# A change to a kernel

A Trainium2 kernel in Tile. Each change is traced through the code before it is run; then its result is given, and at the end why.

## The inputs

From the reference program:

~~~python
D_MODEL = 2048
BATCH = 1
SEQ = 256
DEPTH = 2
N_A = DEPTH // 2
N_B = DEPTH - N_A
POOL_WINDOWS = (2, 4, 8, 16)
N_POOL_GROUPS = len(POOL_WINDOWS)
POOL_GROUP_DIM = D_MODEL // N_POOL_GROUPS
QK_NOPE_DIM = 128
QK_ROPE_DIM = 64
V_HEAD_DIM = 128
N_HEADS = D_MODEL // V_HEAD_DIM
KV_LORA_RANK = D_MODEL // 4
Q_LORA_RANK = ((1536 * D_MODEL // 7168 + 127) // 128) * 128
Q_HEAD_DIM = QK_NOPE_DIM + QK_ROPE_DIM
SM_SCALE = Q_HEAD_DIM ** -0.5
ROPE_THETA = 10000.0
Q_BLOCK = 128
FFN_DIM = ((8 * D_MODEL // 3 + 255) // 256) * 256
N_MOD = 6
EPS = 1e-6
kernel_name = "yoco_pool_mla_adaln_trunk"
_drawn_inputs = setup_inputs
def setup_inputs(seed: int = 0) -> dict:
    key = jax.random.key(seed)
    ks = jax.random.split(key, 32)
    f32 = jnp.float32
    def nrm(k, shape, std):
        return jax.random.normal(k, shape, f32) * std
    def gain(k, shape):
        return 1.0 + 0.02 * jax.random.normal(k, shape, f32)
    D, F, H = D_MODEL, FFN_DIM, N_HEADS
    positions = (jax.random.randint(ks[2], (BATCH, 1), 0, 1024, dtype=jnp.int32)
                 + jnp.arange(SEQ, dtype=jnp.int32)[None, :])
    return {
        "x": nrm(ks[0], (BATCH, SEQ, D), 1.0),
        "c": nrm(ks[1], (BATCH, D), 1.0),
        "positions": positions,
        "mod_w": nrm(ks[3], (DEPTH, D, N_MOD * D), 0.5 * D ** -0.5),
        "mod_b": nrm(ks[4], (DEPTH, N_MOD * D), 0.02),
        "norm_mix": gain(ks[5], (DEPTH, D)),
        "norm_ffn": gain(ks[6], (DEPTH, D)),
        "pool_w": nrm(ks[7], (N_A, N_POOL_GROUPS, POOL_GROUP_DIM, POOL_GROUP_DIM), POOL_GROUP_DIM ** -0.5),
        "pool_scale": gain(ks[8], (N_A, D)),
        "kv_mod_w": nrm(ks[9], (D, 2 * D), 0.5 * D ** -0.5),
        "kv_mod_b": nrm(ks[10], (2 * D,), 0.02),
        "kv_in_norm": gain(ks[11], (D,)),
        "w_dkv": nrm(ks[12], (D, KV_LORA_RANK), D ** -0.5),
        "kv_norm": gain(ks[13], (KV_LORA_RANK,)),
        "w_uk": nrm(ks[14], (KV_LORA_RANK, H * QK_NOPE_DIM), KV_LORA_RANK ** -0.5),
        "w_uv": nrm(ks[15], (KV_LORA_RANK, H * V_HEAD_DIM), KV_LORA_RANK ** -0.5),
        "w_kr": nrm(ks[16], (D, QK_ROPE_DIM), D ** -0.5),
        "w_dq": nrm(ks[17], (N_B, D, Q_LORA_RANK), D ** -0.5),
        "q_norm": gain(ks[18], (N_B, Q_LORA_RANK)),
        "w_uq": nrm(ks[19], (N_B, Q_LORA_RANK, H * Q_HEAD_DIM), Q_LORA_RANK ** -0.5),
        "w_o": nrm(ks[20], (N_B, H * V_HEAD_DIM, D), (H * V_HEAD_DIM) ** -0.5),
        "ffn_gate": nrm(ks[21], (DEPTH, D, F), D ** -0.5),
        "ffn_up": nrm(ks[22], (DEPTH, D, F), D ** -0.5),
        "ffn_down": nrm(ks[23], (DEPTH, F, D), F ** -0.5),
        "final_norm": gain(ks[24], (D,)),
    }
def setup_inputs(seed=0):
    import zlib
    import numpy as np
    out = dict(_drawn_inputs(seed))
    spreads = {}
    factors = {'norm_mix': 8.0,
     'norm_ffn': 6.677,
     'pool_scale': 8.0,
     'kv_mod_b': 8.0,
     'kv_in_norm': 26.648,
     'kv_norm': 33.003,
     'q_norm': 26.88,
     'final_norm': 8.107}
    for name, (base, spread) in spreads.items():
        noise = np.random.default_rng([zlib.crc32(name.encode()), seed]).standard_normal(out[name].shape)
        drawn = base * np.exp(spread * noise) if base else spread * noise
        out[name] = __import__('jax').numpy.asarray(drawn.astype(out[name].dtype))
    for name, factor in factors.items():
        out[name] = (out[name] * factor).astype(out[name].dtype)
    return out
~~~

## The kernel

This version passes the check below.

~~~python
from contextlib import ExitStack, nullcontext
import numpy as np
import concourse.bass as bass
import concourse.tile as tile
from concourse import mybir
from concourse._compat import with_exitstack
F32 = mybir.dt.float32
F32R = mybir.dt.float32r
I32 = mybir.dt.int32
AF = mybir.ActivationFunctionType
ALU = mybir.AluOpType
AX = mybir.AxisListType
P = 128
T = 256
NT = T // P
D = 2048
KD = D // P
CH = 512
ND = D // CH
F = 5632
NF = F // CH
H = 16
NOPE = 128
ROPE = 64
HALF = ROPE // 2
QH = NOPE + ROPE
LORA = 512
KL = LORA // P
SCALE = QH ** -0.5
EPS = 1e-6
WINDOWS = (2, 4, 8, 16)
NEG = -1e30
MAGIC = 12582912.0
C_ID = 0
C_MASK = C_ID + P
C_SWAP = C_MASK + P
C_FREQ = C_SWAP + P
C_SIGN = C_FREQ + 1
C_END = C_SIGN + 1
BAND_W = T + P
FFN_STEPS = "p0 p1 t0 p2 t1 p3 t2 p4 p5 d0 t3 t4 p6 t5 d1 p7 t6 p8 t7 p9 t8 d2 p10 t9 t10 d3".split()
BEGUN = 5
GM_PE = (3, 8, KD - 2, KD - 1)
R_FFN0, R_MLA, R_FFN1 = 0.8, 0.6, 1.0
R_G0, R_G1 = 0, 0
LATE, MLA_LATE = 2, 16
V_C, V_NM, V_NF, V_KVIN, V_KVN, V_QN, V_END = 0, 16, 48, 80, 96, 100, 104
def shape_constants():
    con = np.zeros((P, C_END), np.float32)
    con[:, C_ID:C_ID + P] = np.eye(P, dtype=np.float32)
    q = np.arange(P)
    con[:, C_MASK:C_MASK + P] = np.where(q[None, :] <= q[:, None], 0.0, NEG)
    con[q, C_SWAP + (q ^ HALF)] = 1.0
    freq = (10000.0 ** (-np.arange(0, ROPE, 2, dtype=np.float64) / ROPE)).astype(np.float32)
    con[:, C_FREQ] = freq[q % HALF]
    con[:, C_SIGN] = np.where(q % ROPE < HALF, -1.0, 1.0)
    band = np.zeros((P, len(WINDOWS), BAND_W), np.float32)
    t = np.arange(T)
    for g, w in enumerate(WINDOWS):
        lag = t[None, :] - t[:, None]
        cnt = np.minimum(t + 1, w).astype(np.float32)
        full = np.where((lag >= 0) & (lag < w), np.float32(1.0) / cnt[None, :], np.float32(0.0))
        full = (full - np.eye(T, dtype=np.float32)).astype(np.float32)
        band[:, g, :T] = full[:P]
        band[:, g, T:] = full[P:, P:]
    return con, band.reshape(P, -1)
@with_exitstack
def tile_trunk(ctx: ExitStack, tc: tile.TileContext, a: dict, out: bass.AP):
    nc = tc.nc
    sync, act, dve, pe, pool = nc.sync, nc.scalar, nc.vector, nc.tensor, nc.gpsimd
    const = ctx.enter_context(tc.tile_pool(name="const", bufs=1))
    work = ctx.enter_context(tc.tile_pool(name="work", bufs=1))
    psum = ctx.enter_context(tc.tile_pool(name="psum", bufs=8, space=bass.MemoryType.PSUM))
    n_names = [0]
    def nm(s):
        n_names[0] += 1
        return f"{s}_{n_names[0]}"
    def raw_t(shape, dt=F32):
        return work.tile(shape, dt, tag="raw", bufs=6, name=nm("raw"))
    def hl_t(shape, dt=F32R):
        return work.tile(shape, dt, tag="hl", bufs=6, name=nm("hl"))
    def act_t(shape, dt=F32R):
        return work.tile(shape, dt, tag="act", bufs=8, name=nm("act"))
    def t2k(shape, dt=F32):
        return work.tile(shape, dt, tag="t2k", bufs=7, name=nm("t2k"))
    def small(shape, dt=F32, bufs=4):
        return work.tile(shape, dt, tag="sm", bufs=bufs, name=nm("sm"))
    def ps_t():
        return psum.tile([P, CH], F32, tag="ps", name=nm("ps"))
    con = const.tile([P, C_END], F32, name="con")
    sync.dma_start(con, a["con"])
    ident = con[:, C_ID:C_ID + P]
    mask = con[:, C_MASK:C_MASK + P]
    swap = con[:, C_SWAP:C_SWAP + P]
    ones = const.tile([P, P], F32, name="ones")
    pool.memset(ones, 1.0)
    mhalf = const.tile([P, NT], F32, name="mhalf")
    pool.memset(mhalf, -0.5)
    vrows = t2k([V_END, P])
    sync.dma_start(vrows[V_C:V_C + 16], a["c"].rearrange("b (r q) -> (b r) q", q=P))
    sync.dma_start(vrows[V_NM:V_NM + 32], a["norm_mix"].rearrange("l (r q) -> (l r) q", q=P))
    sync.dma_start(vrows[V_NF:V_NF + 32], a["norm_ffn"].rearrange("l (r q) -> (l r) q", q=P))
    sync.dma_start(vrows[V_KVIN:V_KVIN + 16], a["kv_in_norm"].rearrange("(r q) -> r q", q=P))
    sync.dma_start(vrows[V_KVN:V_KVN + 4], a["kv_norm"].rearrange("(r q) -> r q", q=P))
    sync.dma_start(vrows[V_QN:V_QN + 4], a["q_norm"].rearrange("l (r q) -> (l r) q", q=P))
    vps = ps_t()
    pe.transpose(vps[:, :V_END], vrows, ident[:V_END, :V_END])
    vcol = const.tile([P, V_END], F32, name="vcol")
    dve.tensor_copy(vcol, vps[:, :V_END])
    s_col = const.tile([P, KD], F32, name="s_col")
    act.activation(s_col, vcol[:, V_C:V_C + KD], AF.Silu)
    x = const.tile([P, NT, D], F32, name="x")
    cols = const.tile([P, 10, KD], F32, name="cols")
    class Part:
        def __init__(self, w, b, done):
            self.w, self.b, self.done, self.kt = w, b, done, 0
        def unit(self):
            if self.kt == 0:
                self.acc = work.tile([P, D], F32, tag="acc", bufs=2, name=nm("acc"))
                pool.memset(self.acc, 0.0)
                sync.dma_start(self.acc[0:1, :], self.b)
            r = raw_t([P, D])
            sync.dma_start(r, self.w[self.kt * P:(self.kt + 1) * P, :])
            self.add(r)
            self.kt += 1
            if self.kt == KD:
                self.done(self.acc)
        def add(self, r):
            dve.scalar_tensor_tensor(out=self.acc, in0=r, scalar=s_col[:, self.kt:self.kt + 1],
                                     in1=self.acc, op0=ALU.mult, op1=ALU.add)
    class SharedPart(Part):
        def add(self, r):
            if self.kt == 0:
                self.banks = [ps_t() for _ in range(ND)]
            if self.kt not in GM_PE:
                super().add(r)
                return
            if self.kt == KD - 2:
                for j in range(ND):
                    pe.matmul(self.banks[j], lhsT=ones, rhs=self.acc[:, j * CH:(j + 1) * CH], start=False, stop=False)
            rep = t2k([P, P])
            act.activation(rep, ones, AF.Copy, scale=s_col[:, self.kt:self.kt + 1])
            for j in range(ND):
                pe.matmul(self.banks[j], lhsT=rep, rhs=r[:, j * CH:(j + 1) * CH], start=self.kt == GM_PE[0],
                          stop=self.kt == KD - 1)
    class BlockPart:
        def __init__(self, w, b, col, done, shared):
            self.w, self.b, self.col, self.done, self.shared, self.kt = w, b, col, done, shared, 0
            self.banks = None
        def unit(self):
            pick = slice(self.col, self.col + CH)
            if self.kt == 0:
                self.acc = work.tile([P, 2, CH], F32, tag="acc", bufs=2, name=nm("acc"))
                pool.memset(self.acc, 0.0)
                sync.dma_start(self.acc[0:1], self.b.rearrange("o (i n) -> o i n", i=2)[:, :, pick])
                if self.shared:
                    self.banks = [ps_t() for _ in range(2)]
            r = raw_t([P, 2, 2, CH])
            rows = self.w[self.kt * P:(self.kt + 2) * P, :].rearrange("(k p) (i n) -> p k i n", p=P, i=2)
            for k in range(2):
                sync.dma_start(r[:, k], rows[:, k, :, pick])
            for k in range(2):
                s_ = s_col[:, self.kt + k:self.kt + k + 1]
                if self.shared and k == 1:
                    for i in range(2):
                        pe.matmul(self.banks[i][0:1, :], lhsT=s_, rhs=r[:, k, i, :], start=self.kt == 0,
                                  stop=self.kt == KD - 2)
                else:
                    dve.scalar_tensor_tensor(out=self.acc, in0=r[:, k], scalar=s_, in1=self.acc,
                                             op0=ALU.mult, op1=ALU.add)
            self.kt += 2
            if self.kt == KD:
                self.done(self.acc, self.banks)
    def to_cols(fin):
        def done(acc):
            pt = ps_t()
            for j in range(KD):
                pe.matmul(pt[:, j:j + 1], lhsT=acc[:, j * P:(j + 1) * P], rhs=ones[:, 0:1], start=True, stop=True)
            fin(pt[:, :KD])
        return done
    def shift_to(i):
        return to_cols(lambda pt: dve.tensor_copy(cols[:, i, :], pt))
    def scale_to(i, g):
        return to_cols(lambda pt: dve.scalar_tensor_tensor(
            out=cols[:, i, :], in0=pt, scalar=1.0, in1=vcol[:, g:g + KD], op0=ALU.add, op1=ALU.mult))
    gates = {}
    def gate_to(name):
        def done(acc):
            g = work.tile([P, D], F32, tag="gate", bufs=1, name=nm("gate"))
            for j in range(ND):
                pt = ps_t()
                js = slice(j * CH, (j + 1) * CH)
                pe.matmul(pt, lhsT=ones, rhs=acc[:, js], start=True, stop=True)
                act.activation(g[:, js], pt, AF.Copy)
            gates[name] = g
        return done
    def mod_part(l, i, done):
        cs = slice(i * D, (i + 1) * D)
        return Part(a["mod_w"][l][:, cs], a["mod_b"][l:l + 1, cs], done)
    def kv_part(i, done):
        cs = slice(i * D, (i + 1) * D)
        return Part(a["kv_mod_w"][:, cs], a["kv_mod_b"][None, cs], done)
    C_SM0, C_AM0, C_SF0, C_AF0, C_SKV, C_AKV, C_SM1, C_AM1, C_SF1, C_AF1 = range(10)
    background = []
    def push(part, units=KD):
        background.extend([part] * units)
    def pump(n):
        for _ in range(min(n, len(background))):
            background.pop(0).unit()
    def pump_to(left):
        pump(len(background) - left)
    rate, credit = [0.0], [0.0]
    def tick():
        credit[0] += rate[0]
        while credit[0] >= 1.0:
            credit[0] -= 1.0
            pump(1)
    def split(r, shape):
        tick()
        hi, lo = hl_t(shape), hl_t(shape)
        with tc.high_priority(offset=100):
            act.activation(hi, r, AF.Copy)
        with tc.high_priority(offset=100):
            dve.tensor_tensor(out=lo, in0=r, in1=hi.bitcast(F32), op=ALU.subtract)
        return hi, lo
    early = {}
    def w_unit(src):
        if repr(src) in early:
            return early.pop(repr(src))
        shape = [P, KL, src.shape[1]]
        r = raw_t(shape)
        sync.dma_start(r, src.rearrange("(k p) n -> p k n", p=P))
        return split(r, shape)
    def w_early(src):
        early[repr(src)] = w_unit(src)
    def mm3(dst, sh, sl, wh, wl, first, last):
        pe.matmul(dst, lhsT=sh, rhs=wl, start=first, stop=False)
        pe.matmul(dst, lhsT=sh, rhs=wh, start=False, stop=False)
        pe.matmul(dst, lhsT=sl, rhs=wh, start=False, stop=last)
    def proj_unit(banks, t_, hi, lo, first, last):
        order = [(k, tok) for k in range(KL) for tok in range(NT)]
        if last:
            order.sort(key=lambda o: o[1])
        for k, tok in order:
            ts_ = slice(tok * P, (tok + 1) * P)
            mm3(banks[tok], t_[:, 0, k, ts_], t_[:, 1, k, ts_], hi[:, k, :], lo[:, k, :],
                first and k == 0, last and k == KL - 1)
    def proj(src, tiles):
        banks = [ps_t() for _ in range(NT)]
        for u in range(len(tiles)):
            hi, lo = w_unit(src[u * CH:(u + 1) * CH, :])
            proj_unit(banks, tiles[u], hi, lo, u == 0, u == len(tiles) - 1)
        return banks
    ssq = [None]
    def stat_start():
        ssq[0] = work.tile([P, NT, ND], F32, tag="ssq", bufs=2, name=nm("ssq"))
    def stat_piece(tok, j):
        junk = work.tile([P, CH], mybir.dt.bfloat16, tag="junk", bufs=1, name=nm("junk"))
        act.activation(junk, x[:, tok, j * CH:(j + 1) * CH], AF.Square, accum_out=ssq[0][:, tok, j:j + 1])
    def rsqrt_mean(dst, ss, n):
        v = small([P, NT])
        dve.tensor_scalar(out=v, in0=ss, scalar1=1.0 / n, scalar2=EPS, op0=ALU.mult, op1=ALU.add)
        pool.tensor_tensor(out=dst, in0=v, in1=mhalf, op=ALU.pow)
    def stat_finish():
        with tc.high_priority(offset=2000):
            ss = small([P, NT])
            dve.tensor_reduce(out=ss, in_=ssq[0], axis=AX.X, op=ALU.add)
            rstd = work.tile([P, NT], F32, tag="rstd", bufs=2, name=nm("rstd"))
            rsqrt_mean(rstd, ss, D)
        return rstd
    def scaled(rstd, j):
        pieces = []
        for tok in range(NT):
            xr = t2k([P, CH])
            dve.tensor_scalar(out=xr, in0=x[:, tok, j * CH:(j + 1) * CH], scalar1=rstd[:, tok:tok + 1], scalar2=None,
                              op0=ALU.mult)
            pieces.append(xr)
        return pieces
    def diagonals(rstd):
        dg = t2k([P, NT, P])
        for tok in range(NT):
          with urgent():
            dve.tensor_scalar(out=dg[:, tok, :], in0=ident, scalar1=rstd[:, tok:tok + 1], scalar2=None, op0=ALU.mult)
        return dg
    def modulated(dg, j, targets):
        with urgent() if j == 0 else nullcontext():
            return modulated_(dg, j, targets)
    def modulated_(dg, j, targets):
        tiles = [act_t([P, 2, KL, T]) for _ in targets]
        for h2 in range(2):
            pt = ps_t().rearrange("p (k t) -> p k t", k=2)
            for kk in range(2):
                for tok in range(NT):
                    d0 = j * CH + (2 * h2 + kk) * P
                    pe.matmul(pt[:, kk, tok * P:(tok + 1) * P], lhsT=x[:, tok, d0:d0 + P], rhs=dg[:, tok, :],
                              start=True, stop=True)
            for (ca, cb), t_ in zip(targets, tiles):
                for kk in range(2):
                    k = 2 * h2 + kk
                    scale, bias = (cols[:, i, j * KL + k:j * KL + k + 1] for i in (ca, cb))
                    full = t2k([P, T])
                    act.activation(full, pt[:, kk, :], AF.Identity, scale=scale, bias=bias)
                    act.activation(t_[:, 0, k, :], full, AF.Copy)
                    dve.tensor_tensor(out=t_[:, 1, k, :], in0=full, in1=t_[:, 0, k, :].bitcast(F32), op=ALU.subtract)
        return tiles
    def urgent():
        return tc.high_priority(offset=2000)
    def add_gated(bank, g, tok, j, stat):
        with urgent() if stat else nullcontext():
            add_gated_(bank, g, tok, j, stat)
    def add_gated_(bank, g, tok, j, stat):
        js = slice(j * CH, (j + 1) * CH)
        t_ = t2k([P, CH])
        dve.tensor_tensor(out=t_, in0=bank, in1=g[:, js], op=ALU.mult)
        dve.tensor_tensor(out=x[:, tok, js], in0=x[:, tok, js], in1=t_, op=ALU.add)
        if stat:
            stat_piece(tok, j)
    GATE, UP = range(2)
    def ffn_weights(l):
        return a["ffn_gate"][l], a["ffn_up"][l], a["ffn_down"][l]
    class Begun:
        def __init__(self, w, c, held):
            self.w, self.c, self.held, self.part = w[:, c * CH:(c + 1) * CH], c, held, None
        def block(self, j, t_):
            if not self.held or j == 0:
                self.banks = [ps_t() for _ in range(NT)]
            hi, lo = w_unit(self.w[j * CH:(j + 1) * CH, :])
            ends = not self.held
            proj_unit(self.banks, t_, hi, lo, ends or j == 0, ends or j == ND - 1)
            if not self.held:
                for tok in range(NT):
                    if j == 0:
                        act.activation(self.part[:, tok, :], self.banks[tok], AF.Copy)
                    else:
                        dve.tensor_tensor(out=self.part[:, tok, :], in0=self.banks[tok], in1=self.part[:, tok, :],
                                          op=ALU.add)
        def result(self):
            return [self.banks[tok] if self.held else self.part[:, tok, :] for tok in range(NT)]
    def begin(l, chunks, held):
        begun = {}
        for c in chunks:
            begun[c] = [Begun(w, c, c in held) for w in ffn_weights(l)[:2]]
            if c not in held:
                both = act_t([P, 2, NT, CH], F32)
                for i in range(2):
                    begun[c][i].part = both[:, i]
        return begun
    def ffn(l, hT, gate_name, begun, then, last_piece=None):
        wd = ffn_weights(l)[2]
        mids, nat, groups = {}, {}, [[0, 1, 2], [3, 4, 5], [6, 7, 8], [9, 10]]
        group_end = {g[-1]: g for g in groups}
        def project(c, which):
            if c in begun:
                begun[c][which].block(ND - 1, hT[ND - 1])
                return begun[c][which].result()
            return proj(ffn_weights(l)[which][:, c * CH:(c + 1) * CH], hT)
        def transposed(c):
            m = act_t([P, 2, KL, T])
            for tok in range(NT):
                pt = ps_t()
                for f in range(KL):
                    pe.transpose(pt[:, f * P:(f + 1) * P], nat[c][tok][:, f * P:(f + 1) * P], ident)
                v = pt.rearrange("p (f t) -> p f t", f=KL)
                ts_ = slice(tok * P, (tok + 1) * P)
                act.activation(m[:, 0, :, ts_], v, AF.Copy)
                dve.tensor_tensor(out=m[:, 1, :, ts_], in0=v, in1=m[:, 0, :, ts_].bitcast(F32), op=ALU.subtract)
            mids[c] = m
        def down(g):
            while gate_name not in gates:
                pump(1)
            last = g[-1] == NF - 1
            if last:
                stat_start()
            for j in range(ND):
                js = slice(j * CH, (j + 1) * CH)
                banks = [ps_t() for _ in range(NT)]
                for c in g:
                    hi, lo = w_unit(wd[c * CH:(c + 1) * CH, js])
                    proj_unit(banks, mids[c], hi, lo, c == g[0], c == g[-1])
                if last and j == ND - 1:
                    then()
                for tok in range(NT):
                    add_gated(banks[tok], gates[gate_name], tok, j, last)
                    if last and last_piece:
                        last_piece(tok, j)
        def project_chunk(c):
            gb = project(c, GATE)
            nat[c] = []
            for tok in range(NT):
                sg = t2k([P, CH])
                act.activation(sg, gb[tok], AF.Silu)
                nat[c].append(sg)
            ub = project(c, UP)
            for tok in range(NT):
                dve.tensor_tensor(out=nat[c][tok], in0=ub[tok], in1=nat[c][tok], op=ALU.mult)
        for step in FFN_STEPS:
            {"p": project_chunk, "t": transposed, "d": lambda i: down(groups[i])}[step[0]](int(step[1:]))
        return stat_finish()
    cos_t = const.tile([P, T], F32, name="cos_t")
    sin_t = const.tile([P, T], F32, name="sin_t")
    def rope_tables():
        pos_i = t2k([P, T], I32)
        sync.dma_start(pos_i, a["positions"][0:1, :].to_broadcast([P, T]))
        ang = t2k([P, T])
        dve.tensor_copy(ang, pos_i)
        dve.tensor_scalar(out=ang, in0=ang, scalar1=con[:, C_FREQ:C_FREQ + 1], scalar2=None, op0=ALU.mult)
        two_pi = 2.0 * np.pi
        parts, rest = [], two_pi
        for bits in (4, 11, 19):
            c_ = float(np.floor(rest * 2.0 ** bits) / 2.0 ** bits)
            parts.append(c_)
            rest -= c_
        parts.append(float(rest))
        kk = t2k([P, T])
        for unit in (65536.0, 1.0):
            dve.tensor_scalar(out=kk, in0=ang, scalar1=1.0 / (two_pi * unit), scalar2=MAGIC, op0=ALU.mult, op1=ALU.add)
            dve.tensor_scalar(out=kk, in0=kk, scalar1=MAGIC, scalar2=None, op0=ALU.subtract)
            for c_ in parts:
                dve.scalar_tensor_tensor(out=ang, in0=kk, scalar=-c_ * unit, in1=ang, op0=ALU.mult, op1=ALU.add)
        angc = t2k([P, T])
        dve.tensor_scalar(out=angc, in0=ang, scalar1=float(np.pi / 2), scalar2=None, op0=ALU.add)
        dve.tensor_scalar(out=kk, in0=angc, scalar1=float(np.pi), scalar2=-two_pi, op0=ALU.is_gt, op1=ALU.mult)
        dve.tensor_tensor(out=angc, in0=angc, in1=kk, op=ALU.add)
        for t_ in (ang, angc):
            dve.tensor_scalar(out=t_, in0=t_, scalar1=3.1415925, scalar2=-3.1415925, op0=ALU.min, op1=ALU.max)
        act.activation(cos_t, angc, AF.Sin)
        act.activation(sin_t, ang, AF.Sin)
        dve.tensor_scalar(out=sin_t, in0=sin_t, scalar1=con[:, C_SIGN:C_SIGN + 1], scalar2=None, op0=ALU.mult)
    def rope_start(bank):
        t_ = t2k([P, 2, T])
        act.activation(t_[:, 0, :], bank, AF.Copy)
        return t_
    def rope_end(t_, dsts):
        pt = ps_t()
        pe.matmul(pt[:, :T], lhsT=swap, rhs=t_[:, 0, :], start=True, stop=True)
        dve.tensor_tensor(out=t_[:, 1, :], in0=pt[:, :T], in1=sin_t, op=ALU.mult)
        dve.tensor_tensor(out=t_[:, 0, :], in0=t_[:, 0, :], in1=cos_t, op=ALU.mult)
        for rows, dst in dsts:
            dve.tensor_tensor(out=dst, in0=t_[rows, 0, :], in1=t_[rows, 1, :], op=ALU.add)
    for tok in range(NT):
        sync.dma_start(x[:, tok, :], a["x"][0, tok * P:(tok + 1) * P, :])
    band = hl_t([P, len(WINDOWS), BAND_W], F32)
    sync.dma_start(band, a["band"].rearrange("p (g n) -> p g n", g=len(WINDOWS)))
    psc = hl_t([P, D], F32)
    stat_start()
    for tok in range(NT):
        for j in range(ND):
            stat_piece(tok, j)
    rstd = stat_finish()
    push(mod_part(0, 0, shift_to(C_SM0)))
    push(mod_part(0, 1, scale_to(C_AM0, V_NM)))
    pump(KD)
    flat = hl_t([P, len(WINDOWS), T], F32)
    pooled = [act_t([P, 2, KL, T], F32) for _ in range(2)]
    for g in range(ND):
        pieces = scaled(rstd, g)
        pt = ps_t()
        pe.matmul(pt[:, :T], lhsT=ones, rhs=band[:, g, :T], start=True, stop=False)
        pe.matmul(pt[:, P:T], lhsT=ones, rhs=band[:, g, T:], start=False, stop=True)
        act.activation(flat[:, g, :], pt[:, :T], AF.Copy)
        for h2 in range(2):
            pt = ps_t().rearrange("p (k t) -> p k t", k=2)
            for i in range(2):
                ks = slice((2 * h2 + i) * P, (2 * h2 + i + 1) * P)
                pe.matmul(pt[:, i, :], lhsT=pieces[0][:, ks], rhs=band[:, g, :T], start=True, stop=False)
                pe.matmul(pt[:, i, P:T], lhsT=pieces[1][:, ks], rhs=band[:, g, T:], start=False, stop=True)
            act.activation(pooled[g // 2][:, g % 2, 2 * h2:2 * h2 + 2, :], pt, AF.Copy)
    rope_tables()
    pump(KD)
    wp = []
    for g in range(ND):
        wp.append(act_t([P, KL, CH], F32))
        sync.dma_start(wp[g], a["pool_w"][0, g].rearrange("(k p) n -> p k n", p=P))
    ps_row = t2k([P, CH])
    for j in range(ND):
        sync.dma_start(ps_row[j * 32:j * 32 + 1, :], a["pool_scale"][0:1, j * CH:(j + 1) * CH])
    for j in range(ND):
        pt = ps_t()
        pe.matmul(pt, lhsT=ones[j * 32:j * 32 + 1, :], rhs=ps_row[j * 32:j * 32 + 1, :], start=True, stop=True)
        act.activation(psc[:, j * CH:(j + 1) * CH], pt, AF.Copy)
    cs = slice(2 * D, 3 * D)
    gm = SharedPart(a["mod_w"][0][:, cs], a["mod_b"][0:1, cs], None)
    def gm_done(acc):
        g = work.tile([P, D], F32, tag="gate", bufs=1, name=nm("gate"))
        for j in range(ND):
            js = slice(j * CH, (j + 1) * CH)
            dve.tensor_tensor(out=g[:, js], in0=gm.banks[j], in1=psc[:, js], op=ALU.mult)
        gates["pool"] = g
    gm.done = gm_done
    push(gm)
    y = [act_t([P, D], F32) for _ in range(NT)]
    for g in range(ND):
        d_ = pooled[g // 2][:, g % 2]
        for k in range(KL):
            kt = g * KL + k
            sh = t2k([P, T])
            act.activation(sh, flat[:, g, :], AF.Copy, scale=cols[:, C_SM0, kt:kt + 1])
            dve.scalar_tensor_tensor(out=d_[:, k, :], in0=d_[:, k, :], scalar=cols[:, C_AM0, kt:kt + 1], in1=sh,
                                     op0=ALU.mult, op1=ALU.add)
        for tok in range(NT):
            pt = ps_t()
            for k in range(KL):
                pe.matmul(pt, lhsT=d_[:, k, tok * P:(tok + 1) * P], rhs=wp[g][:, k, :], start=k == 0, stop=k == KL - 1)
            act.activation(y[tok][:, g * CH:(g + 1) * CH], pt, AF.Copy)
        pump(KD // ND)
    stat_start()
    for g in range(ND):
        for tok in range(NT):
            add_gated(y[tok][:, g * CH:(g + 1) * CH], gates["pool"], tok, g, True)
    rstd = stat_finish()
    def sf_block(l, j, cshift, cscale, shared=False):
        def done(acc, banks):
            pt = ps_t()
            rows = []
            if banks:
                for bank in banks:
                    rows.append(t2k([P, CH]))
                    act.activation(rows[-1][0:1, :], bank[0:1, :], AF.Copy)
            for i in range(2):
                for k in range(KL):
                    dst, ks = pt[:, i * KL + k:i * KL + k + 1], slice(k * P, (k + 1) * P)
                    pe.matmul(dst, lhsT=acc[:, i, ks], rhs=ones[:, 0:1], start=True, stop=not rows)
                    if rows:
                        pe.matmul(dst, lhsT=rows[i][0:1, ks], rhs=ones[0:1, 0:1], start=False, stop=True)
            js = slice(j * KL, (j + 1) * KL)
            g0 = V_NF + l * KD + j * KL
            dve.tensor_copy(cols[:, cshift, js], pt[:, :KL])
            dve.scalar_tensor_tensor(out=cols[:, cscale, js], in0=pt[:, KL:2 * KL], scalar=1.0,
                                     in1=vcol[:, g0:g0 + KL], op0=ALU.add, op1=ALU.mult)
        cs = slice(3 * D, 5 * D)
        return BlockPart(a["mod_w"][l][:, cs], a["mod_b"][l:l + 1, cs], j * CH, done, shared)
    def start_ffn(l, rstd, cshift, cscale, late):
        dg = diagonals(rstd)
        begun = begin(l, range(BEGUN), (0,))
        hT = []
        for j in range(ND):
            hT += modulated(dg, j, [(cscale, cshift)])
            if j < ND - 1:
                todo = KD // 2 if j + 1 >= ND - late else 0
                for n, (c, which) in enumerate((c, w) for c in begun for w in (GATE, UP)):
                    begun[c][which].block(j, hT[j])
                    if todo:
                        pump(1)
                        todo -= 1
                pump(todo)
        return hT, begun
    for j in range(ND):
        push(sf_block(0, j, C_SF0, C_AF0, j == 0), KD // 2)
    pump(KD // 2)
    push(mod_part(0, 5, gate_to("ffn0")))
    push(kv_part(0, shift_to(C_SKV)))
    push(kv_part(1, scale_to(C_AKV, V_KVIN)))
    push(mod_part(1, 0, shift_to(C_SM1)))
    push(mod_part(1, 1, scale_to(C_AM1, V_NM + KD)))
    push(mod_part(1, 2, gate_to("mla")))
    for j in range(ND):
        push(sf_block(1, j, C_SF1, C_AF1), KD // 2)
    push(mod_part(1, 5, gate_to("ffn1")))
    L1_MLA, L1_FFN = KD + 2 * KD + KD, LATE * (KD // 2) + KD
    hT, begun = start_ffn(0, rstd, C_SF0, C_AF0, ND - 1)
    rate[0] = R_FFN0
    pump(R_G0)
    def then_attention():
        pump_to(L1_MLA + MLA_LATE)
        rate[0] = 0.0
        for j in range(2):
            w_early(a["w_dkv"][j * CH:(j + 1) * CH, :])
    rstd = ffn(0, hT, "ffn0", begun, then_attention)
    rate[0] = R_MLA
    dg = diagonals(rstd)
    hkv = [modulated(dg, j, [(C_AKV, C_SKV)])[0] for j in range(ND)]
    wkr = raw_t([P, KD, ROPE])
    sync.dma_start(wkr, a["w_kr"].rearrange("(k p) n -> p k n", p=P))
    wkr_h, wkr_l = hl_t([P, KD, 2, ROPE]), hl_t([P, KD, 2, ROPE])
    for i in range(2):
        act.activation(wkr_h[:, :, i, :], wkr, AF.Copy)
        dve.tensor_tensor(out=wkr_l[:, :, i, :], in0=wkr, in1=wkr_h[:, :, i, :].bitcast(F32), op=ALU.subtract)
    ckv = proj(a["w_dkv"], hkv)
    krb = ps_t()
    for k in range(KD):
        th, tl = (hkv[k // KL][:, i, k % KL, :] for i in range(2))
        wh, wl = (w[:, k].rearrange("p i n -> p (i n)") for w in (wkr_h, wkr_l))
        pe.matmul(krb[:, :T], lhsT=wl, rhs=th, start=k == 0, stop=False)
        pe.matmul(krb[:, :T], lhsT=wh, rhs=th, start=False, stop=False)
        pe.matmul(krb[:, :T], lhsT=wh, rhs=tl, start=False, stop=k == KD - 1)
    kr_t = rope_start(krb[:, :T])
    def latent(banks, g):
        ss = small([P, NT])
        for tok in range(NT):
            junk = work.tile([P, CH], mybir.dt.bfloat16, tag="junk", bufs=1, name=nm("junk"))
            act.activation(junk, banks[tok], AF.Square, accum_out=ss[:, tok:tok + 1])
        r = small([P, NT])
        rsqrt_mean(r, ss, LORA)
        t_ = act_t([P, 2, KL, T])
        nat = []
        for tok in range(NT):
            n_ = t2k([P, CH])
            dve.tensor_scalar(out=n_, in0=banks[tok], scalar1=r[:, tok:tok + 1], scalar2=None, op0=ALU.mult)
            nat.append(n_)
        for h2 in range(2):
            pt = ps_t().rearrange("p (k t) -> p k t", k=2)
            for kk in range(2):
                for tok in range(NT):
                    pe.transpose(pt[:, kk, tok * P:(tok + 1) * P],
                                 nat[tok][:, (2 * h2 + kk) * P:(2 * h2 + kk + 1) * P], ident)
            for kk in range(2):
                k = 2 * h2 + kk
                gcol = vcol[:, g + k:g + k + 1]
                act.activation(t_[:, 0, k, :], pt[:, kk, :], AF.Copy, scale=gcol)
                dve.scalar_tensor_tensor(out=t_[:, 1, k, :], in0=pt[:, kk, :], scalar=gcol,
                                         in1=t_[:, 0, k, :].bitcast(F32), op0=ALU.mult, op1=ALU.subtract)
        return t_
    ckvT = latent(ckv, V_KVN)
    KG = 4
    def keys_values(g):
        mem = act_t([P, 2 * KG * T], F32)
        kT = mem[:, :KG * T].rearrange("p (h t) -> p h t", h=KG)
        v = mem[:, KG * T:].rearrange("p (t n) -> p t n", t=NT)
        gs = slice(g * KG * P, (g + 1) * KG * P)
        hi, lo = w_unit(a["w_uk"][:, gs])
        head_T(kT, KG, lambda h, k: hi[:, k, h * P:(h + 1) * P], lambda h, k: lo[:, k, h * P:(h + 1) * P], ckvT)
        vb = proj(a["w_uv"][:, gs], [ckvT])
        for tok in range(NT):
            act.activation(v[:, tok, :], vb[tok], AF.Copy)
        return kT, v
    def head_T(dst, n, wh, wl, t_):
        for h0 in range(0, n, 2):
            pt = ps_t().rearrange("p (h t) -> p h t", h=2)
            for h in range(2):
                for k in range(KL):
                    pe.matmul(pt[:, h, :], lhsT=wl(h0 + h, k), rhs=t_[:, 0, k, :], start=k == 0, stop=False)
                    pe.matmul(pt[:, h, :], lhsT=wh(h0 + h, k), rhs=t_[:, 0, k, :], start=False, stop=False)
                    pe.matmul(pt[:, h, :], lhsT=wh(h0 + h, k), rhs=t_[:, 1, k, :], start=False, stop=k == KL - 1)
            act.activation(dst[:, h0:h0 + 2, :], pt, AF.Copy)
    kv = [keys_values(g) for g in range(H // KG - 1)]
    krT = const.tile([P, 2, T], F32, name="krT")
    pool.memset(krT, 0.0)
    rope_end(kr_t, [(slice(0, ROPE), krT[0:ROPE, 0, :]), (slice(ROPE, P), krT[ROPE:P, 1, :])])
    pump_to(L1_MLA)
    hmx = [modulated(dg, j, [(C_AM1, C_SM1)])[0] for j in range(ND)]
    cq = proj(a["w_dq"][0], hmx)
    kv.append(keys_values(H // KG - 1))
    cqT = latent(cq, V_QN)
    HG = 2
    w_uq = a["w_uq"][0]
    class Heads:
        pass
    def project_heads(g):
        o = Heads()
        n = HG * T
        if g % 2 == 0:
            q_mem[0] = act_t([P, 2, n + T], F32)
        mem = q_mem[0][:, g % 2, :]
        o.qT = mem[:, :n].rearrange("p (h t) -> p h t", h=HG)
        o.qrT = mem[:, n:]
        kT, v = kv[g * HG // KG]
        h0 = g * HG % KG
        o.kT, o.v = kT[:, h0:h0 + HG, :], v[:, :, h0 * P:(h0 + HG) * P]
        rq = raw_t([P, KL, HG * QH])
        sync.dma_start(rq, w_uq[:, g * HG * QH:(g + 1) * HG * QH].rearrange("(k p) n -> p k n", p=P))
        tick()
        q_h, q_l = ([t_[:, :KL * HG * NOPE].rearrange("p (k h n) -> p k h n", k=KL, h=HG),
                     t_[:, KL * HG * NOPE:].rearrange("p (k h n) -> p k h n", k=KL, h=HG)]
                    for t_ in (hl_t([P, KL * HG * QH]), hl_t([P, KL * HG * QH])))
        src = rq.rearrange("p k (h n) -> p k h n", h=HG)
        with tc.high_priority(offset=100):
            for i, ns in ((1, slice(NOPE, QH)), (0, slice(0, NOPE))):
                act.activation(q_h[i], src[:, :, :, ns], AF.Copy)
                dve.tensor_tensor(out=q_l[i], in0=src[:, :, :, ns], in1=q_h[i].bitcast(F32), op=ALU.subtract)
        qb = ps_t()
        for k in range(KL):
            wh, wl = (w[1][:, k].rearrange("p h n -> p (h n)") for w in (q_h, q_l))
            pe.matmul(qb[:, :T], lhsT=wl, rhs=cqT[:, 0, k, :], start=k == 0, stop=False)
            pe.matmul(qb[:, :T], lhsT=wh, rhs=cqT[:, 0, k, :], start=False, stop=False)
            pe.matmul(qb[:, :T], lhsT=wh, rhs=cqT[:, 1, k, :], start=False, stop=k == KL - 1)
        t_ = rope_start(qb[:, :T])
        head_T(o.qT, HG, lambda h, k: q_h[0][:, k, h, :], lambda h, k: q_l[0][:, k, h, :], cqT)
        def finish():
            rope_end(t_, [(slice(0, P), o.qrT)])
        o.finish = finish
        return o
    def probabilities(o, h):
        sp = ps_t()
        kTh, qTh = o.kT[:, h, :], o.qT[:, h, :]
        kr, qr = krT[:, h, :], o.qrT
        pe.matmul(sp[:, 0:P], lhsT=qTh[:, 0:P], rhs=kTh[:, 0:P], start=True, stop=False)
        pe.matmul(sp[:, 0:P], lhsT=qr[:, 0:P], rhs=kr[:, 0:P], start=False, stop=True)
        pe.matmul(sp[:, P:3 * P], lhsT=qTh[:, P:T], rhs=kTh, start=True, stop=False)
        pe.matmul(sp[:, P:3 * P], lhsT=qr[:, P:T], rhs=kr, start=False, stop=True)
        s_ = t2k([P, 3, P])
        act.activation(s_[:, 1, :], sp[:, P:2 * P], AF.Copy, scale=SCALE)
        for b in (0, 2):
            dve.scalar_tensor_tensor(out=s_[:, b, :], in0=sp[:, b * P:(b + 1) * P], scalar=SCALE, in1=mask,
                                     op0=ALU.mult, op1=ALU.add)
        nmx = small([P, 3])
        dve.tensor_reduce(out=nmx, in_=s_, axis=AX.X, op=ALU.max, negate=True)
        dve.tensor_tensor(out=nmx[:, 1:2], in0=nmx[:, 1:2], in1=nmx[:, 2:3], op=ALU.min)
        ls = small([P, NT])
        act.activation(s_[:, 0, :], s_[:, 0, :], AF.Exp, bias=nmx[:, 0:1], accum_out=ls[:, 0:1])
        act.activation(s_[:, 1:3, :], s_[:, 1:3, :], AF.Exp, bias=nmx[:, 1:2], accum_out=ls[:, 1:2])
        rl = small([P, NT])
        dve.reciprocal(rl, ls)
        act.activation(s_[:, 0, :], s_[:, 0, :], AF.Copy, scale=rl[:, 0:1])
        dve.tensor_scalar(out=s_[:, 1:3, :], in0=s_[:, 1:3, :], scalar1=rl[:, 1:2], scalar2=None, op0=ALU.mult)
        return s_
    def turned(s_):
        pp = ps_t()
        for b in range(3):
            pe.transpose(pp[:, b * P:(b + 1) * P], s_[:, b, :], ident)
        pT = t2k([P, 3 * P])
        act.activation(pT, pp[:, :3 * P], AF.Copy)
        return pT
    def weighted(o, pT, ob, h):
        hs = slice(h * P, (h + 1) * P)
        pe.matmul(ob[:, h, :], lhsT=o.v[:, 0, hs], rhs=pT[:, 0:T], start=True, stop=False)
        pe.matmul(ob[:, h, P:T], lhsT=o.v[:, 1, hs], rhs=pT[:, T:3 * P], start=False, stop=True)
    q_mem = [None]
    oT = []
    def output(g, o, probs):
        if g % 2 == 0:
            oT.append(act_t([P, 2, KL, T]))
        ob = ps_t().rearrange("p (h t) -> p h t", h=HG)
        for h in range(HG):
            weighted(o, probs[h], ob, h)
        hs = slice((g % 2) * HG, (g % 2 + 1) * HG)
        act.activation(oT[-1][:, 0, hs, :], ob, AF.Copy)
        dve.tensor_tensor(out=oT[-1][:, 1, hs, :], in0=ob, in1=oT[-1][:, 0, hs, :].bitcast(F32), op=ALU.subtract)
    pairs = H // HG
    heads = [project_heads(g) for g in range(2)]
    for o in heads:
        o.finish()
    late = None
    for g in range(pairs + 1):
        if g < pairs:
            probs = [probabilities(heads[g], h) for h in range(HG)]
        if late:
            turn = [turned(s_) for s_ in late]
        if g + 2 < pairs:
            heads.append(project_heads(g + 2))
        if late:
            output(g - 1, heads[g - 1], turn)
        if g + 2 < pairs:
            heads[-1].finish()
        late = probs
    pump_to(min(len(background), 4 * (KD // 2) + KD))
    stat_start()
    for j in range(ND):
        ob = proj(a["w_o"][0][:, j * CH:(j + 1) * CH], oT)
        if j == ND - 2:
            rate[0] = 0.0
            pump_to(L1_FFN)
        if j == ND - 1:
            for w in ffn_weights(1)[:2]:
                w_early(w[0:CH, 0:CH])
        for tok in range(NT):
            add_gated(ob[tok], gates["mla"], tok, j, True)
    rstd = stat_finish()
    hT, begun = start_ffn(1, rstd, C_SF1, C_AF1, LATE)
    rate[0] = R_FFN1
    pump(R_G1)
    fn = act_t([P, D], F32)
    ends = []
    def last_piece(tok, j):
        js = slice(j * CH, (j + 1) * CH)
        if not ends:
            ends.extend(act_t([P, D], F32) for _ in range(NT))
            sync.dma_start(fn, a["final_norm"][None, :].to_broadcast([P, D]))
        dve.tensor_tensor(out=ends[tok][:, js], in0=x[:, tok, js], in1=fn[:, js], op=ALU.mult)
    rstd = ffn(1, hT, "ffn1", begun, lambda: None, last_piece)
    for tok in range(NT):
        for half in range(2):
            hs = slice(half * D // 2, (half + 1) * D // 2)
            r_ = rstd[:, tok:tok + 1]
            if half == 0:
                act.activation(ends[tok][:, hs], ends[tok][:, hs], AF.Copy, scale=r_)
            else:
                dve.tensor_scalar(out=ends[tok][:, hs], in0=ends[tok][:, hs], scalar1=r_, scalar2=None, op0=ALU.mult)
            sync.dma_start(out[0, tok * P:(tok + 1) * P, hs], ends[tok][:, hs])
_INS = ["x", "c", "positions", "mod_w", "mod_b", "norm_mix", "norm_ffn", "pool_w", "pool_scale", "kv_mod_w", "kv_mod_b",
        "kv_in_norm", "w_dkv", "kv_norm", "w_uk", "w_uv", "w_kr", "w_dq", "q_norm", "w_uq", "w_o", "ffn_gate", "ffn_up",
        "ffn_down", "final_norm"]
def kernel(**inputs):
    import concourse.bacc as bacc
    from concourse.bass_utils import run_bass_kernel_spmd
    nc = bacc.Bacc("TRN2", target_bir_lowering=False, num_devices=1, dynamic_dma_scratch_size=1024)
    con, band = shape_constants()
    arrays, aps = {}, {}
    for name, v in [(n, inputs[n]) for n in _INS] + [("con", con), ("band", band)]:
        v = np.ascontiguousarray(v)
        arrays[f"in_{name}_dram"] = v
        aps[name] = nc.dram_tensor(f"in_{name}_dram", v.shape, mybir.dt.from_np(v.dtype), kind="ExternalInput").ap()
    out = nc.dram_tensor("out_0_dram", (1, T, D), F32, kind="ExternalOutput").ap()
    with tile.TileContext(nc) as tc:
        tile_trunk(tc, aps, out)
    r = run_bass_kernel_spmd(nc, [arrays], core_ids=[0])
    return r.results[0]["out_0_dram"]
~~~

## The check

Each version is built for the chip and then run in the instruction-level simulator with its race detector on. The run must end, and the outputs must be finite and agree with the reference within bounds. A version can fail by a data race, a semaphore race, a deadlock, NaN or inf, wrong values, a read of memory that it has not written, or a refusal by the build. The simulator fills memory that was never written with NaN and refuses most reads of bytes that still belong to an earlier tile. Tile gives a tile its slot at its first write; tiles of one tag take their slots in the order in which the code first writes them, while other ready work may be reordered; a deadlock over slots is found when the kernel is built.

## Change 1, to the kernel above

~~~diff
--- before.py
+++ after.py
@@ -41,9 +41,8 @@
 FFN_STEPS = "p0 p1 t0 p2 t1 p3 t2 p4 p5 d0 t3 t4 p6 t5 d1 p7 t6 p8 t7 p9 t8 d2 p10 t9 t10 d3".split()
 BEGUN = 5
 GM_PE = (3, 8, KD - 2, KD - 1)
-R_FFN0, R_MLA, R_FFN1 = 0.8, 0.6, 1.0
-R_G0, R_G1 = 0, 0
-LATE, MLA_LATE = 2, 16
+G0_UNITS, G1_UNITS = 18, 18
+LATE, MLA_LATE, WO_LATE = 2, 10, 8
 V_C, V_NM, V_NF, V_KVIN, V_KVN, V_QN, V_END = 0, 16, 48, 80, 96, 100, 104
 def shape_constants():
     con = np.zeros((P, C_END), np.float32)
@@ -207,14 +206,17 @@
     def pump(n):
         for _ in range(min(n, len(background))):
             background.pop(0).unit()
-    def pump_to(left):
-        pump(len(background) - left)
-    rate, credit = [0.0], [0.0]
+    rate, credit, goal = [0.0], [0.0], [10 ** 6]
     def tick():
         credit[0] += rate[0]
         while credit[0] >= 1.0:
             credit[0] -= 1.0
-            pump(1)
+            if len(background) > goal[0]:
+                pump(1)
+    def plan(left, units):
+        pump(len(background) - goal[0])
+        goal[0], credit[0] = left, 0.0
+        rate[0] = (len(background) - left) / units if units else 0.0
     def split(r, shape):
         tick()
         hi, lo = hl_t(shape), hl_t(shape)
@@ -345,7 +347,7 @@
                 for i in range(2):
                     begun[c][i].part = both[:, i]
         return begun
-    def ffn(l, hT, gate_name, begun, then, last_piece=None):
+    def ffn(l, hT, gate_name, begun, after_gate, then, last_piece=None):
         wd = ffn_weights(l)[2]
         mids, nat, groups = {}, {}, [[0, 1, 2], [3, 4, 5], [6, 7, 8], [9, 10]]
         group_end = {g[-1]: g for g in groups}
@@ -365,9 +367,10 @@
                 act.activation(m[:, 0, :, ts_], v, AF.Copy)
                 dve.tensor_tensor(out=m[:, 1, :, ts_], in0=v, in1=m[:, 0, :, ts_].bitcast(F32), op=ALU.subtract)
             mids[c] = m
-        def down(g):
-            while gate_name not in gates:
-                pump(1)
+        def down(i):
+            g = groups[i]
+            if i == 0:
+                plan(*after_gate)
             last = g[-1] == NF - 1
             if last:
                 stat_start()
@@ -394,7 +397,7 @@
             for tok in range(NT):
                 dve.tensor_tensor(out=nat[c][tok], in0=ub[tok], in1=nat[c][tok], op=ALU.mult)
         for step in FFN_STEPS:
-            {"p": project_chunk, "t": transposed, "d": lambda i: down(groups[i])}[step[0]](int(step[1:]))
+            {"p": project_chunk, "t": transposed, "d": down}[step[0]](int(step[1:]))
         return stat_finish()
     cos_t = const.tile([P, T], F32, name="cos_t")
     sin_t = const.tile([P, T], F32, name="sin_t")
@@ -556,17 +559,17 @@
     for j in range(ND):
         push(sf_block(1, j, C_SF1, C_AF1), KD // 2)
     push(mod_part(1, 5, gate_to("ffn1")))
-    L1_MLA, L1_FFN = KD + 2 * KD + KD, LATE * (KD // 2) + KD
+    n_ffn1, n_blocks, n_mix = KD, KD // 2, KD
+    n_late = n_ffn1 + LATE * n_blocks
+    n_all = n_ffn1 + ND * n_blocks + n_mix
     hT, begun = start_ffn(0, rstd, C_SF0, C_AF0, ND - 1)
-    rate[0] = R_FFN0
-    pump(R_G0)
+    plan(n_all + 4 * KD, G0_UNITS)
     def then_attention():
-        pump_to(L1_MLA + MLA_LATE)
-        rate[0] = 0.0
+        plan(n_all + MLA_LATE, 0)
         for j in range(2):
             w_early(a["w_dkv"][j * CH:(j + 1) * CH, :])
-    rstd = ffn(0, hT, "ffn0", begun, then_attention)
-    rate[0] = R_MLA
+    rstd = ffn(0, hT, "ffn0", begun, (n_all + MLA_LATE, 82), then_attention)
+    plan(n_all, 8)
     dg = diagonals(rstd)
     hkv = [modulated(dg, j, [(C_AKV, C_SKV)])[0] for j in range(ND)]
     wkr = raw_t([P, KD, ROPE])
@@ -636,7 +639,7 @@
     krT = const.tile([P, 2, T], F32, name="krT")
     pool.memset(krT, 0.0)
     rope_end(kr_t, [(slice(0, ROPE), krT[0:ROPE, 0, :]), (slice(ROPE, P), krT[ROPE:P, 1, :])])
-    pump_to(L1_MLA)
+    plan(n_all - n_mix - WO_LATE, 14)
     hmx = [modulated(dg, j, [(C_AM1, C_SM1)])[0] for j in range(ND)]
     cq = proj(a["w_dq"][0], hmx)
     kv.append(keys_values(H // KG - 1))
@@ -742,13 +745,12 @@
         if g + 2 < pairs:
             heads[-1].finish()
         late = probs
-    pump_to(min(len(background), 4 * (KD // 2) + KD))
+    plan(n_late, 14)
     stat_start()
     for j in range(ND):
         ob = proj(a["w_o"][0][:, j * CH:(j + 1) * CH], oT)
         if j == ND - 2:
-            rate[0] = 0.0
-            pump_to(L1_FFN)
+            plan(n_late, 0)
         if j == ND - 1:
             for w in ffn_weights(1)[:2]:
                 w_early(w[0:CH, 0:CH])
@@ -756,8 +758,7 @@
             add_gated(ob[tok], gates["mla"], tok, j, True)
     rstd = stat_finish()
     hT, begun = start_ffn(1, rstd, C_SF1, C_AF1, LATE)
-    rate[0] = R_FFN1
-    pump(R_G1)
+    plan(0, G1_UNITS)
     fn = act_t([P, D], F32)
     ends = []
     def last_piece(tok, j):
@@ -766,7 +767,7 @@
             ends.extend(act_t([P, D], F32) for _ in range(NT))
             sync.dma_start(fn, a["final_norm"][None, :].to_broadcast([P, D]))
         dve.tensor_tensor(out=ends[tok][:, js], in0=x[:, tok, js], in1=fn[:, js], op=ALU.mult)
-    rstd = ffn(1, hT, "ffn1", begun, lambda: None, last_piece)
+    rstd = ffn(1, hT, "ffn1", begun, (0, 0), lambda: None, last_piece)
     for tok in range(NT):
         for half in range(2):
             hs = slice(half * D // 2, (half + 1) * D // 2)
~~~

### Trace

1. The diff, hunk by hunk.
- Constants: `R_*` and `R_G*` go; `G0_UNITS`, `G1_UNITS` = 18 and `WO_LATE` = 8 arrive; `MLA_LATE` goes from 16 to 10.
- `pump_to` goes; `goal` and `plan` arrive; `tick` pumps only while `len(background) > goal[0]`.
- `ffn` takes `after_gate`; `down` takes an index and replaces `while gate_name not in gates` by `plan(*after_gate)` at i == 0; the step table calls `down` directly.
- Trunk: `n_all`, `n_late` and six `plan` calls replace rates and `pump_to`; both `ffn` calls gain a tuple.
- Affected tags are those of pumped units: `raw`, `acc`, `gate`, PSUM `ps`, and the tile `cols`. No shape or `bufs` changes.

2. Names. `pump_to`, `L1_MLA`, `L1_FFN`, `R_FFN0`, `R_MLA`, `R_FFN1`, `R_G0` and `R_G1` had uses in the trunk; every one lies on a removed line. `groups` and `gate_name` are still closed over by `down`. `"d": down` receives `int(step[1:])`, and `g = groups[i]` restores the list. The Python resolves.

3. The queue at the first `plan`. `push(sf_block(0, j, ...), KD // 2)` gives 4*8 = 32, and `pump(KD // 2)` leaves 24. Then come ffn0 16, SKV 16, AKV 16, SM1 16, AM1 16, mla 16, SF1 32, ffn1 16: 168 in all. `start_ffn(0, ..., ND - 1)` has `late` = 3, so `todo` is 8 for j = 0, 1, 2 and 24 units leave; 144 remain. `rate` is 0.0 here, so `tick` adds none. SF0 blocks 1 to 3 are finished before `modulated` reads them, as before.

4. `plan(n_all + 4 * KD, G0_UNITS)`: n_all = 16 + 32 + 16 = 64, so left = 128. `pump(144 - 10**6)` has a negative range and does nothing. The rate is 16/18. Ticks before `d0`: p0 to p4 are begun chunks, one `w_unit` for each of two projections, so 10; p5 runs two `proj` of four units, so 8. The total of 18 matches. Is gate "ffn0" surely there when `d0` reads it, if rounding gives 15 pumps? `down(0)` calls `plan`, whose first line `pump(len(background) - goal[0])` completes to 128, which is the end of the ffn0 part. Its `done` sets `gates["ffn0"]` before `add_gated`. The removed loop is covered.

5. `plan(74, 82)`: rate 54/82 = 0.659. Remaining ticks are d0 12, p6 to p10 40, d1 12, d2 12, d3 8, so 84. By the last tick 54 pumps are due, and the guard `len(background) > goal[0]` stops at 74. Marks: SKV ends at 112, AKV at 96, SM1 at 80; 74 leaves AM1 with 10 units. `then_attention` calls `plan(74, 0)`, fills any shortfall, sets rate 0, and the two `w_early` ticks pump nothing. No division by zero: `if units else 0.0`.

6. `plan(n_all, 8)`: rate 10/8 = 1.25, exact in binary. `hkv` reads C_AKV and C_SKV, both finished by 96. Ticks: `proj(w_dkv)` has four units, two early without a tick, so 2; three `keys_values` of two each, so 6. Eight ticks give 10 pumps and 64 remain. Are C_SM1 and C_AM1 complete before `hmx`? AM1 ends exactly at 64, and the following `plan(n_all - n_mix - WO_LATE, 14)` first pumps to goal 64. The `cols` writes precede the reads in code, so Tile orders them.

7. That plan sets goal 40 and rate 24/14 = 1.714. Ticks: `w_dq` 4, `keys_values(3)` 2, `project_heads` 8, so 14. The mla part ends at 16 pumps: nine ticks give 15.4, so the tenth finishes it, inside the fourth `project_heads`. Its `done` takes a `gate` slot (bufs=1) and four `ps` tiles. Does the gate slot free? The last reads of the ffn0 gate are in `add_gated` of `d3`, traced earlier, and they depend on nothing later. Are eight PSUM banks enough? At that place `sp` and `pp` of earlier heads have their readers already traced, `qb` is not yet written, and each gate bank is read by its own `act.activation(g[:, js], pt, AF.Copy)`. Code-order live banks stay well under eight.

8. The same count for ticks 1 to 6: `cq` holds two banks through `keys_values(3)`, with head_T or `vb` using two more, and no `done` falls there (at most 10 of 16 units). For AM1's `done` at tick 8 of the preceding plan, `vb` is two banks and `pt` one; `ckv` and `krb` have been read. That is no slot cycle.

9. Two pumps in one tick: each takes a `raw` tile (bufs=6) read by its DVE add before the next is traced. In `project_heads`, `rq` is written first and stays live across the tick, so code-order liveness is two. A unit uses no `hl` tile, and the unshared SF1 blocks use no `t2k`, so the six `hl` slots see the same order as before. `acc` has two slots and one part is open at a time; SF1's `[P, 2, CH]` is 4 KiB, below the 8 KiB slot.

10. After the heads, `plan(n_late, 14)`: n_late = 16 + 2*8 = 32. It pumps to 40 (SF1 block 0 done, mla gate present), then rate 8/14. Twelve ticks run before the j == 2 test, not 14, giving 6 pumps. Does that leave block 1 short? `plan(n_late, 0)` there pumps the last two to 32, with two `ob` banks and one `pt` live. The count mismatch is closed. `add_gated` finds `gates["mla"]`.

11. `start_ffn(1, ..., LATE)`: blocks 0 and 1 are done. At j = 0, `todo` is 0; at j = 1 eight units finish block 2; at j = 2 eight finish block 3. Each precedes the `modulated` that reads it. 16 units remain, and `plan(0, 18)` has `pump(16 - 32)`, which does nothing. Eighteen ticks or `plan(0, 0)` in `down(0)` finish the gate. Its slot waits for the mla gate's reads, all traced earlier. Background is then empty, and later ticks at rate 0 do nothing.

12. Arithmetic. Each unit keeps its `kt` order, so sums are unchanged. New instructions are none; only positions move, and Tile derives the waits from the accesses at their new places.

13. Weighing. No missing producer, no slot cycle and no new operand appears. The riskiest new access is the mla gate's `done` inside the head loop with SF1 block 0 behind it; the ready copies of each bank and the earlier last read of the ffn0 gate close it. The residual risk is an unforeseen slot deadlock. The forecast is a pass.

Verdict before the run: it passes the check (chance of passing: 91 in 100).

### Result

The version passed the check.

## Why change 1 passed

A near version deadlocked:

~~~text
DeadlockException: Deadlock detected!
Tile gate_491_2361 (needed by I-2364, InstActivation from kernel.py::193) is waiting for a slot of tag 'gate' of pool 'work' (bufs=1); all of that tag's slots are held by gate_397_2021.
Tile acc_516_2482 (needed by I-2483, InstMemset from kernel.py::153) is waiting for a slot of tag 'acc' of pool 'work' (bufs=2); all of that tag's slots are held by acc_496_2374, acc_506_2428.
Tile ps_505_2417 (needed by I-2418, InstMatmult from kernel.py::525) is waiting for a slot of tag 'ps' of pool 'psum' (bufs=8); all of that tag's slots are held by ps_187_727, ps_188_728, ps_194_767, ps_195_768, ps_492_2362, ps_493_2365, ps_494_2368, ps_495_2371.
[cut]
~~~

From that version to this one:

~~~diff
--- before.py
+++ after.py
@@ -207,5 +207,5 @@
         for _ in range(min(n, len(background))):
             background.pop(0).unit()
-    rate, credit, goal = [0.0], [0.0], [0]
+    rate, credit, goal = [0.0], [0.0], [10 ** 6]
     def tick():
         credit[0] += rate[0]
@@ -570,4 +570,5 @@
             w_early(a["w_dkv"][j * CH:(j + 1) * CH, :])
     rstd = ffn(0, hT, "ffn0", begun, (n_all + MLA_LATE, 82), then_attention)
+    plan(n_all, 8)
     dg = diagonals(rstd)
     hkv = [modulated(dg, j, [(C_AKV, C_SKV)])[0] for j in range(ND)]
~~~

The place most easily broken is the first `plan` call, `plan(n_all + 4 * KD, G0_UNITS)`. `plan` begins with `pump(len(background) - goal[0])`, so the initial `goal` decides how much runs there. With `goal` at `[10 ** 6]`, 144 - 10**6 is negative and nothing is pumped.

The near version had `goal` at `[0]`, so that call traced all 144 queued units before `p0`. Tile's message fits. By the name counter, `ps_187`, `ps_188`, `ps_194` and `ps_195` are the banks of held chunk 0 of `start_ffn(0, ...)`. `gate_397` is likely the "ffn0" gate, read only by `add_gated` in the later `down`. `gate_491` is then likely the "mla" gate, waiting for the single `gate` slot; its copies cannot drain `ps_492` to `ps_495`. All eight banks are held, so `ps_505`, likely an SF1 block's column bank, cannot start. The FFN's own banks come after it in tag order, so the `gate` reads never arrive.

The deciding rule, from the statement on slots under "The check" and the message: tiles of one tag take slots in code order. Here the "mla" gate is traced only in the head loop, after the last "ffn0" read. The build found the deadlock, so no program reached a chip; the pass settles nothing about one.

The trace in hindsight. The forecast was right. Step 4 decided it: `pump(144 - 10**6)` "has a negative range and does nothing", so the queue is not drained early. Step 7 then put the "mla" gate after the last "ffn0" read, and step 13 named that gate as the riskiest access, the one the near version likely stuck on. No step asked what a smaller initial `goal` would do.

One false count: step 1's "six `plan` calls" in the trunk; there are seven, counting the one in `then_attention`, with an eighth in `down`. The other numbers recount correctly: 168, 144, 84 ticks, 10 pumps to 64, 24 to 40, 6 plus 2 to 32.

The pass settles step 13's doubt about an unforeseen slot deadlock. No step rested on left-out lines.

To carry over. When a scheduler's catch-up call drains a queue to a stored goal, work out what its first call does with the initial goal. Check that no drained unit takes a single-slot tile before the earlier holder's last read in code order.
